# A change to a kernel

A Trainium2 kernel in raw Bass. Each change is traced through the code before it is run; then its result is given, and at the end why.

## The inputs

From the reference program:

~~~python
D_MODEL = 1024
BATCH = 1
SEQ = 2048
DEPTH = 1
ATTN_HEADS = 8
ATTN_KV_HEADS = 2
ATTN_HEAD_DIM = 64
Q_PER_KV = ATTN_HEADS // ATTN_KV_HEADS
WINDOW = 128
ATTN_BLOCK = WINDOW
ATTN_WIDTH = ATTN_HEADS * ATTN_HEAD_DIM
KV_WIDTH = ATTN_KV_HEADS * ATTN_HEAD_DIM
HGRN_HEADS = 4
HGRN_KEY_DIM = 128
HGRN_VAL_DIM = 128
HGRN_WIDTH = HGRN_HEADS * HGRN_VAL_DIM
HGRN_KEY_WIDTH = HGRN_HEADS * HGRN_KEY_DIM
HGRN_CHUNK = 32
MIX_WIDTH = ATTN_WIDTH + HGRN_WIDTH
IN_SPLITS = [ATTN_WIDTH, KV_WIDTH, KV_WIDTH, HGRN_KEY_WIDTH, HGRN_KEY_WIDTH, HGRN_WIDTH, HGRN_WIDTH]
IN_WIDTH = sum(IN_SPLITS)
N_GROUPS = 4
EXPERTS_PER_GROUP = 8
N_EXPERTS = N_GROUPS * EXPERTS_PER_GROUP
TOP_K = 2
EXPERT_FF = D_MODEL // 4
NORM_EPS = 1e-6
NEG_INF = -1e30
CHUNK = 64
N_LEFT_CHUNKS = 8
BAND = (N_LEFT_CHUNKS + 1) * CHUNK
A_HEADS = 8
A_HEAD_DIM = 64
A_WIDTH = A_HEADS * A_HEAD_DIM
REL_CLIP = 256
B_HEADS = 8
B_HEAD_DIM = 64
B_WIDTH = B_HEADS * B_HEAD_DIM
IDX_HEADS = 8
IDX_DIM = 32
def setup_inputs(seed=0):
    out = dict(first_inputs(seed))
    for name, value in second_inputs(seed + 1).items():
        if name != "x":
            out[name + "_2"] = value
    return out
def setup_inputs(seed=0):
    import zlib
    import numpy as np
    out = dict(_drawn_inputs(seed))
    spreads = {}
    factors = {'ln1_pre': 4.233,
     'ln1_post': 4.482,
     'ln2_post': 8.0,
     'attn_sinks': 3.5,
     'attn_out_norm': 5.726,
     'hgrn_lb': 8.0,
     'hgrn_out_norm': 7.426,
     'b_router_group': 8.0,
     'b_router_expert': 5.827,
     'norm_gain_2': 5.774,
     'b_merge_2': 8.0,
     'rel_bias_2': 8.0}
    for name, (base, spread) in spreads.items():
        noise = np.random.default_rng([zlib.crc32(name.encode()), seed]).standard_normal(out[name].shape)
        drawn = base * np.exp(spread * noise) if base else spread * noise
        out[name] = __import__('jax').numpy.asarray(drawn.astype(out[name].dtype))
    for name, factor in factors.items():
        out[name] = (out[name] * factor).astype(out[name].dtype)
    return out
~~~

## The kernel

This version passes the check below. Parts that the changes do not touch are left out, as marked.

~~~python
import math
from contextlib import ExitStack, contextmanager
import numpy as np
import concourse.bass as bass
from concourse import mybir
F32 = mybir.dt.float32
F32R = mybir.dt.float32r
I32 = mybir.dt.int32
U32 = mybir.dt.uint32
ALU = mybir.AluOpType
ACT = mybir.ActivationFunctionType
AX = mybir.AxisListType
P = 128
T = 2048
D = 1024
KD = D // P
NB = T // P
EPS = 1e-6
NEG = -1e30
GONE = -3e38
AH, AKV, HD = 8, 2, 64
AW, KVW = AH * HD, AKV * HD
HH, HK = 4, 128
HW_ = HH * HK
# ... lines 25 to 29 left out
CW, LEFT = 64, 8
BAND = LEFT * CW + P
CLIP = 256
BH = 8
IH, ID = 8, 32
TOPK = 256
# ... lines 36 to 42 stand in the diff
    same = (r[:, None] // CH) == (r[None, :] // CH)
    sq = np.zeros((P, 6, P), np.float32)
    sq[:, C_ID] = np.eye(P)
    sq[:, C_TRI] = same & (r[:, None] <= r[None, :])
# ... lines 47 to 52 left out
    alibi = np.where(((dist >= 0) & (dist < P))[:, None, :], -slopes[None, :, None] * dist[:, None, :], NEG).astype(np.float32)
# ... lines 54 to 74 left out
def semaphores(nc, stage):
    held = []
    def sem(name):
        held.append(nc.alloc_semaphore(f"{stage}_{name}"))
        return held[-1]
    yield sem
    nc.clear_and_free_semaphores(held)
    nc.all_engine_barrier()
def pairs(eng, n, body):
    with eng.Fori(0, n // 2 - 1) as j:
        for u in range(2):
            body(2 * j + u, u, j + 1, False)
    body(n - 2, 0, n // 2, False)
    body(n - 1, 1, n // 2, True)
def settle(g, eng):
    eng.sem_inc(g.tick, 1)
def head(v, out, x):
    return v.tensor_copy(out.bitcast(F32R), x)
def rest(v, out, x, top):
    return v.tensor_tensor(out.bitcast(F32R), x, top, ALU.subtract)
def one_pass(nc, out, lhsT, rhs, **where):
    return nc.tensor.matmul(out, lhsT.bitcast(F32R), rhs.bitcast(F32R), **where)
class Net:
    pass
def stage_modulation(nc, g):
    with ExitStack() as x:
        sb = lambda n, s, d=F32: x.enter_context(nc.sbuf_tensor(n, s, d))
        sem = x.enter_context(semaphores(nc, "modulation"))
# ... lines 103 to 108 left out
        diag = sb("ada_diag", [P, 2, KD, P])
# ... lines 110 to 113 left out
        small, wload, sig, cact, mm, used, diags, grows = map(
            sem, "small_loaded ada_w_loaded c_sigmoid c_silu mod_product mod_added diag_ready gate_rows".split())
        wload = [wload, sem("ada_w_loaded_odd")]
        CHUNKS = 6 * D // 512
# ... lines 118 to 131 left out
            def _(act):
                act.dma_start(g.win1[:], g.w_in[0].rearrange("(k p) n -> p k n", p=P)).then_inc(g.win1_loaded, 16)
                act.wait_ge(small, 16 * 7)
                nc.scalar.activation(ccol[:, 1, :], ccol[:, 0, :], ACT.Sigmoid).then_inc(sig, 1)
# ... lines 136 to 187 left out
        sb = lambda n, s, d=F32: x.enter_context(nc.sbuf_tensor(n, s, d))
        sem = x.enter_context(semaphores(nc, "project1"))
# ... lines 190 to 195 left out
        va = sb("p1_va", [P, 2, P])
# ... lines 197 to 212 left out
            def _(sp):
                for r in range(2):
                    sp.dma_start(lbr[:, r, :], g.hgrn_lb[r:r + 1, :].to_broadcast([P, HW_])).then_inc(lb_loaded, 16)
                def load(i, u, uses, last):
                    sp.wait_ge(x_free, i + 1)
                    sp.dma_start(xb[:, u, :], g.x[0, bass.ds(i * P, P), :]).then_inc(x_loaded[u], 16)
                pairs(sp, NB, load)
# ... lines 220 to 359 left out
def overlapped(eng, n, step, ring=2):
# ... lines 361 to 377 left out
        sb = lambda n, s, d=F32: x.enter_context(nc.sbuf_tensor(n, s, d))
        sem = x.enter_context(semaphores(nc, "mix"))
# ... lines 380 to 400 left out
        at = sb("m_att", [P, AW])
# ... lines 402 to 410 left out
        bank = [x.enter_context(nc.psum_tensor(f"m_bank{b}", [P, 512], F32)) for b in range(8)]
# ... lines 412 to 418 left out
        loaded, x_loaded = ([sem(f"{n}_{u}") for u in range(2)] for n in ("block_loaded", "x_loaded"))
# ... lines 420 to 657 left out
                v.sem_inc(s["loads_free"], 2)
# ... lines 659 to 726 left out
                            v.sem_inc(s["loads_free"], 1)
# ... lines 728 to 769 left out
def stage_route(nc, g):
    with ExitStack() as x:
        sb = lambda n, s, d=F32: x.enter_context(nc.sbuf_tensor(n, s, d))
        sem = x.enter_context(semaphores(nc, "route"))
# ... lines 774 to 792 left out
        consts, arg, expd, arg2, exp2, onehots, counted, routed, zeroed, scattered, tokens = map(
            sem, "consts group_arg group_exp pair_arg pair_exp onehots counted routed ids_zeroed ids_scattered token_ids".split())
        with nc.Block() as block:
            @block.sync
            def _(sp):
                sp.dma_start(ec[:], g.c_expert[:, :]).then_inc(consts, 16)
            @block.scalar
            def _(act):
                act.wait_ge(arg, 1)
                nc.scalar.activation(gt[:], gt[:], ACT.Exp).then_inc(expd, 1)
                act.wait_ge(arg2, 1)
                nc.scalar.activation(gw[:, 1, :], gw[:, 1, :], ACT.Exp).then_inc(exp2, 1)
            @block.tensor
            def _(pe):
                pe.wait_ge(onehots, 1)
                nc.tensor.matmul(pc[:], g.square[:, C_BEFORE, :], both[:], start=True, stop=True)
                nc.tensor.matmul(pt[:], g.square[:, C_ONES, :], both[:], start=True, stop=True).then_inc(counted, 1)
# ... lines 810 to 823 left out
            def _(v):
# ... lines 825 to 903 left out
                for n in range(2):
# ... lines 905 to 915 left out
                    last = V.tensor_tensor(g.route[:, :, n], rk[:, 0, :], rk[:, 1, :], ALU.add)
                    v.drain()
                v.drain().then_inc(routed, 1)
def stage_experts(nc, g):
    RING = 4
# ... lines 921 to 925 left out
        sb = lambda n, s, d=F32: x.enter_context(nc.sbuf_tensor(n, s, d))
        sem = x.enter_context(semaphores(nc, "experts"))
# ... lines 928 to 932 left out
        xT = sb("e_rowsT", [P, KD, P])
# ... lines 934 to 940 left out
        py = x.enter_context(nc.psum_tensor("e_py", [P, 2, 512], F32))
# ... lines 942 to 944 left out
        w_loaded, gathered, stored = ([sem(f"{n}_{u}") for u in range(RING)] for n in ("tile_w_loaded", "gathered", "tile_stored"))
        with nc.Block() as block:
            @block.sync
            def _(sp):
                def load(i, u, uses):
                    e = sp.value_load(g.tile_expert[0:1, bass.ds(i, 1)], min_val=0, max_val=NE - 1)
                    sp.wait_ge(s["w_free"], i + 1)
                    for n, w in enumerate((g.w_exp_gate, g.w_exp_up)):
                        sp.dma_start(wgu[:, u, :, n * FF:(n + 1) * FF], w[0, bass.ds(e, 1)].rearrange("o (k p) f -> p (o k) f", p=P)).then_inc(w_loaded[u], 16)
                    sp.dma_start(wd[:, u, :, :], g.w_exp_down[0, bass.ds(e, 1)].rearrange("o (k p) n -> p (o k) n", p=P)).then_inc(w_loaded[u], 16)
                rings(sp, load)
# ... lines 956 to 1055 left out
def stage_combine(nc, g):
    NW = BH * HD + 2 * HD + IH * ID + ID + IH
    CB = BH * HD + 2 * HD
    with ExitStack() as x:
        sb = lambda n, s, d=F32: x.enter_context(nc.sbuf_tensor(n, s, d))
        sem = x.enter_context(semaphores(nc, "combine"))
# ... lines 1062 to 1071 left out
        xT = sb("b_xT", [P, 2, KD, P])
# ... lines 1073 to 1084 left out
        loaded, gathered, stored_f, stored_t = ([sem(f"{n}_{u}") for u in range(2)] for n in ("block_loaded", "block_gathered", "front_stored", "tail_stored"))
        with nc.Block() as block:
            @block.sync
            def _(sp):
                sp.dma_start(ng[:], g.norm_gain_2[0, :].rearrange("(k p) -> p k", p=P), allow_slow_non_contiguous=True).then_inc(s["w_loaded"], 16)
                wi = g.w_in_2[0].rearrange("(k p) n -> p k n", p=P)
                sp.dma_start(w[:, :, 0:CB], wi[:, :, W2["qb"]:W2["qb"] + CB]).then_inc(s["w_loaded"], 16)
                sp.dma_start(w[:, :, CB:], wi[:, :, W2["iq"]:W2["iq"] + NW - CB]).then_inc(s["w_loaded"], 16)
                def load(i, u, uses, last):
                    sp.wait_ge(s["gather_free"], i + 1)
                    sp.dma_start(xb[:, u, :], g.x1[bass.ds(i * P, P), :]).then_inc(loaded[u], 16)
                    sp.dma_start(rope[:, u, :], g.c_rope[bass.ds(i * P, P), :]).then_inc(loaded[u], 16)
                pairs(sp, NB, load)
# ... lines 1098 to 1143 left out
            def _(act):
                def step(f, t):
# ... lines 1146 to 1155 left out
                    if t:
# ... lines 1157 to 1170 left out
                        for dst, src in ((g.xn3T.rearrange("(k p) t -> p k t", p=P)[:, :, cols], xT[:, u, :, :]),
# ... lines 1172 to 1177 left out
                            act.dma_start(dst, src).then_inc(stored_t[u], 16)
# ... lines 1179 to 1183 left out
            def _(v):
# ... lines 1185 to 1191 left out
                v.wait_ge(s["w_loaded"], 48)
                def fetch_route(i, u):
                    V.tensor_copy(rt[:, u, :], g.route[:, bass.ds(i, 1), :].rearrange("p o n -> p (o n)")).then_inc(s["route_ready"], 1)
                def step(f, t):
# ... lines 1196 to 1202 left out
                    if f:
# ... lines 1204 to 1217 left out
                        v.wait_ge(loaded[u], 32 * uses)
# ... lines 1219 to 1221 left out
                    if t:
                        i, u, uses = t
                        v.wait_ge(s["nat_ready"], i + 1)
                        for at, dh, r, c in ((0, HD, 8, 0), (CB, ID, 4, 16)):
                            q = nat[:, u, at:at + 9 * dh].rearrange("p (h d) -> p h d", d=dh)
                            lo, hi = q[:, :, 0:r], q[:, :, r:2 * r]
                            cos, sin = (rope[:, u, c + k * r:c + k * r + r].unsqueeze(1).to_broadcast([P, 9, r]) for k in range(2))
                            for n, (a_, b_) in enumerate(((lo, cos), (hi, sin), (hi, cos), (lo, sin))):
                                V.tensor_tensor(rot[:, n, :, 0:r], a_, b_, ALU.mult)
                            v.drain()
                            V.tensor_tensor(lo, rot[:, 0, :, 0:r], rot[:, 1, :, 0:r], ALU.subtract)
                            V.tensor_tensor(hi, rot[:, 2, :, 0:r], rot[:, 3, :, 0:r], ALU.add)
                            v.drain()
                        v.drain().then_inc(s["rotated"], 1)
# ... lines 1236 to 1497 stand in the diff
    PAIRS = NH // 2
    KW = BAND if banded else T
    TILES = [min(BAND // P, i + 1) if banded else i + 1 for i in range(NB)]
    WIDTHS = [[512] * (n // 4) + [P * (n % 4)] * (n % 4 > 0) for n in TILES]
    first = [0]
    for widths in WIDTHS:
        first.append(first[-1] + NH * len(widths))
    STEPS = [(i, p) for i in range(NB) for p in range(PAIRS)]
    KH = NH if banded else 1
    PIECE = 512
# ... lines 1508 to 1512 left out
    with ExitStack() as x:
        sb = lambda n, s, d=F32: x.enter_context(nc.sbuf_tensor(f"{name}_{n}", s, d))
        sem = x.enter_context(semaphores(nc, name))
        q = sb("q", [P, 2, NH, P])
        q_parts = [sb(f"q_{part}", [P, 2, NH, P]) for part in ("head", "rest")]
# ... lines 1518 to 1520 left out
        if banded:
            bias = sb("bias", [P, NH, KW])
# ... lines 1523 to 1525 left out
        else:
            bias = sb("pen", [P, 2, T])
# ... lines 1528 to 1532 left out
        L = sb("sums", [P, 2, NH])
# ... lines 1534 to 1537 left out
        const, qk, s_read, m_ready, p_ready, tp, pt_read, pv, scaled, y_ready, bias_ready, ext_stored, rows_stored = map(
            sem, "consts_loaded qk_done scores_read max_ready probs_ready probsT_done probsT_read pv_done probs_scaled gated bias_ready table_stored rows_stored".split())
        q_ready, k_head, k_ready, raw_free = map(sem, "q_parts_ready k_heads_ready k_parts_ready raw_free".split())
        q_loaded, pen_loaded, gate_loaded, stored, raw_loaded = ([sem(f"{n}_{u}") for u in range(2)] for n in ("q_loaded", "pen_loaded", "gate_loaded", "stored", "raw_loaded"))
        v_loaded = [sem(f"v_loaded_{n}") for n in range(4)]
# ... lines 1543 to 1547 left out
        with nc.Block() as block:
            @block.sync
            def _(sp):
# ... lines 1551 to 1559 left out
                def load_v(grp):
                    rows = (g.va2 if banded else g.vb)[pad + grp * 512:pad + (grp + 1) * 512, :]
# ... lines 1562 to 1592 left out
            def _(pool):
                for i in range(NB):
                    u = i % 2
                    pool.wait_ge(q_loaded[u], 32 * (i // 2 + 1))
                    if i >= 2:
                        pool.wait_ge(qk, first[i - 1])
                    settle(g, pool)
                    head(nc.gpsimd, q_parts[0][:, u, :, :], q[:, u, :, :])
                    pool.drain()
                    rest(nc.gpsimd, q_parts[1][:, u, :, :], q[:, u, :, :], q_parts[0][:, u, :, :]).then_inc(q_ready, 1)
# ... lines 1603 to 1689 left out
                def evacuate(i, p, c, m):
                    n, w = turned(i, p, c, m), WIDTHS[i][c]
                    act.wait_ge(tp, n + 1)
                    if n >= 4:
                        act.wait_ge(pv, (n - 4) // 2 + 1)
                    nc.scalar.activation(PT[:, n % 4, 0:w], bt[n % TB][:, 0:w], ACT.Copy).then_inc(pt_read, 1)
# ... lines 1696 to 1775 left out
def stage_output(nc, g):
    with ExitStack() as x:
        sb = lambda n, s, d=F32: x.enter_context(nc.sbuf_tensor(n, s, d))
        sem = x.enter_context(semaphores(nc, "output"))
# ... lines 1780 to 1791 left out
        w_loaded, half_ready, br, br_read, merged, out_done, out_read, res, ssq, msq, rs, freed, front_free = map(
            sem, "w_loaded half_ready branch_done branch_read merged out_done out_read residual sum_squares mean_square rs_ready loads_free front_free".split())
        loaded, x_loaded, stored = ([sem(f"{n}_{u}") for u in range(2)] for n in ("loaded", "x_loaded", "stored"))
        with nc.Block() as block:
            @block.sync
            def _(sp):
                sp.dma_start(fg[:], g.final_norm_gain_2.rearrange("(o n) -> o n", o=1).to_broadcast([P, D])).then_inc(w_loaded, 16)
                def load(i, u, uses, last):
                    sp.wait_ge(front_free, i + 1)
                    cols = bass.ds(i * P, P)
                    for n, src in enumerate((g.yaT, g.ybT)):
                        sp.dma_start(y[:, u, n, :, :], src.rearrange("(k p) t -> p k t", p=P)[:, :, cols]).then_inc(loaded[u], 16)
                    sp.dma_start(gz[:, u, :, :], g.gzT.rearrange("(k p) t -> p k t", p=P)[:, :, cols]).then_inc(loaded[u], 16)
                    sp.wait_ge(freed, i + 1)
                    sp.dma_start(xb[:, u, :], g.x2[cols, :]).then_inc(x_loaded[u], 16)
                pairs(sp, NB, load)
# ... lines 1808 to 1822 left out
            def _(pe):
# ... lines 1824 to 1826 left out
                def branches(i, u, uses):
                    pe.wait_ge(loaded[u], 48 * uses)
                    for n in range(2):
                        for m in range(2):
                            pe.wait_ge(br_read, 4 * i + 2 * n + m + 1)
                            for c in range(4):
                                for k in range(4):
                                    at = (4 * m + c) * P
# ... lines 1835 to 1849 left out
            def _(act):
                for u in range(2):
                    act.sem_inc(stored[u], 16)
                def step(f, t):
                    if t:
                        i, u, uses = t
                        act.wait_ge(res, 3 * i + 2)
                        nc.scalar.activation(junk[:], r[:, u, :], ACT.Square, accum_out=sm[:, 0:1]).then_inc(ssq, 1)
                        act.wait_ge(res, 3 * i + 3)
                        act.dma_start(g.out[0, bass.ds(i * P, P), :], r[:, u, :]).then_inc(stored[u], 16)
# ... lines 1860 to 1863 left out
            def _(v):
                V = nc.vector
                v.sem_inc(freed, 2)
                v.sem_inc(front_free, 2)
                v.wait_ge(w_loaded, 16)
                def step(f, t):
                    if f:
                        i, u, uses = f
                        for n in range(2):
                            for m in range(2):
                                v.wait_ge(br, 4 * i + 2 * n + m + 1)
                                ks = slice(4 * m, 4 * m + 4)
# ... lines 1876 to 1878 left out
                    if t:
# ... lines 1880 to 1885 left out
                        v.drain().then_inc(freed, 1)
# ... lines 1887 to 1891 left out
                overlapped(v, NB, step)
_INS = ["x", "c", "ln1_pre", "ln1_post", "ln2_pre", "ln2_post", "w_ada", "b_ada", "w_in", "attn_sinks", "attn_out_norm",
        "hgrn_lb", "hgrn_out_norm", "w_out", "w_router_group", "b_router_group", "w_router_expert", "b_router_expert",
# ... lines 1895 to 1901 stand in the diff
        sb = lambda n, s, d=F32: x.enter_context(nc.sbuf_tensor(n, s, d))
        g.square = sb("square", [P, 6, P])
        g.scale = sb("norm_scale", [P, 2, KD])
        g.shift = sb("norm_shift", [P, 2, KD])
        g.gate = sb("gate_rows", [P, 2, D])
        g.tick = x.enter_context(nc.semaphore("tick"))
        g.win1_loaded = x.enter_context(nc.semaphore("win1_loaded"))
        with nc.sbuf_tensor("win1", [P, KD, IN1], F32) as g.win1:
# ... lines 1910 to 1912 left out
        g.route = sb("route", [P, NB, 4], I32)
        g.tile_expert = sb("tile_expert", [P, NT], I32)
        stage_mix(nc, g)
# ... lines 1916 to 1925 stand in the diff
        g.w_last = sb("w_last", [P, KD, D])
        stage_attend(nc, g, False)
        stage_output(nc, g)
# ... lines 1929 to 1948 left out
~~~

## The check

Each version is built for the chip and then run in the instruction-level simulator with its race detector on. The run must end, and the outputs must be finite and agree with the reference within bounds. A version can fail by a data race, a semaphore race, a deadlock, NaN or inf, wrong values, a read of memory that it has not written, or a refusal by the build. The simulator fills memory that was never written with NaN and refuses most reads of bytes that still belong to an earlier tile.

## Change 1, to the kernel above

~~~diff
--- before.py
+++ after.py
@@ -36,7 +36,6 @@
 ROPE = 24
 W2 = dict(qa=0, ka=512, va=1024, ga=1536, qb=2048, kb=2560, vb=2624, gb=2688, iq=3200, ik=3456, iw=3488, za=3496, zb=4520)
 IN2 = 5544
-NA = 5 * 512
 C_ID, C_TRI, C_AFTER, C_BEFORE, C_ONES, C_CHUNK = range(6)
 def shape_constants():
     r = np.arange(P)
@@ -1236,262 +1235,260 @@
                         v.sem_inc(s["gather_free"], 1)
                 fetch_route(0, 0)
                 overlapped(v, NB, step)
-GROUPS = T // 512
-def growing(eng, unit, body):
-    for q in range(GROUPS):
-        start = 4 * unit * (q * (q + 1) // 2)
-        with eng.Fori(0, 2) as j:
-            for u in range(2):
-                body(4 * q + 2 * j + u, u, 2 * q + j + 1, start + (2 * j + u) * (unit * (q + 1)), q)
-def stage_index_scores(nc, g):
+LATE = [(name, W2[name] + c * P, c) for name, n in (("qa", 4), ("ka", 4), ("va", 4), ("ga", 4), ("gb", 4), ("za", 8), ("zb", 8)) for c in range(n)]
+def stage_late(nc, g):
+    TG = T // 512
+    UNITS = [(t, c) for t in range(TG) for c in range(len(LATE))]
+    BLOCKS = list(range(2, NB))
+    WIDE = [P * (i + 1) for i in BLOCKS]
+    AT = [sum(WIDE[:b]) for b in range(len(BLOCKS) + 1)]
+    CHUNKS = [[512] * (n // 512) + [n % 512] * (n % 512 > 0) for n in WIDE]
+    DOTS = [(b, h, c) for b in range(len(BLOCKS)) for h in range(IH) for c in range(len(CHUNKS[b]))]
+    FIRST = [sum(IH * len(w) for w in CHUNKS[:b]) for b in range(len(BLOCKS) + 1)]
+    DB, RB, WB, OB = 6, 6, 4, 4
+    NBL = len(BLOCKS)
+    def program():
+        order, credit, dots = [], 0.0, 0
+        for n, (t, c) in enumerate(UNITS):
+            natural = LATE[c][0] == "va"
+            for m in range(4 * KD if natural else KD):
+                order.append(("product", n, m))
+                if n >= 2:
+                    credit += 0.375 if natural else 1.5
+                while credit >= 1.0 and dots < len(DOTS):
+                    order.append(("dot", dots, 0))
+                    dots, credit = dots + 1, credit - 1.0
+            order.append(("end", n, 0))
+        return order
+    ORDER = program()
     with ExitStack() as x:
         sb = lambda n, s, d=F32: x.enter_context(nc.sbuf_tensor(n, s, d))
-        sem = x.enter_context(semaphores(nc, "index_scores"))
-        ik = sb("i_k", [P, T])
-        iq = sb("i_q", [P, 2, IH, P])
-        qs = sb("i_q_parts", [P, 2, IH, P])
-        ks = sb("i_k_parts", [P, T])
-        iw = sb("i_w", [P, 2, IH])
-        caus = sb("i_causal", [P, 2, 4 * P])
-        rel = sb("i_relu", [P, 4, 512])
-        sc = sb("i_score", [P, 2, T])
-        pl = [x.enter_context(nc.psum_tensor(f"i_logits{n}", [P, 512], F32)) for n in range(8)]
-        k_loaded, parts, dot, relu, acc, freed, sc_free = map(sem, "ik_loaded parts_ready dots_done relu_done accumulated loads_free score_free".split())
-        loaded, stored = ([sem(f"{n}_{u}") for u in range(2)] for n in ("iq_loaded", "score_stored"))
+        sem = x.enter_context(semaphores(nc, "late"))
+        xT = sb("l_xT", [P, 2, KD, 512])
+        w = sb("l_w", [P, WB, KD, P])
+        out = sb("l_out", [P, OB, 512])
+        bm = sb("l_bmerge", [P, 2 * KD])
+        ks = sb("l_k_parts", [P, T])
+        iq = sb("l_q", [P, 2, IH, P])
+        qs = sb("l_q_parts", [P, 2, IH, P])
+        iw = sb("l_iw", [P, NB, IH])
+        diag = sb("l_diagonal", [P, 2, P])
+        rel = sb("l_relu", [P, RB, 512])
+        sc = sb("l_score", [P, AT[-1]])
+        work = sb("l_work", [P, 2, T])
+        ik, tie, rank = work[:, 0, :], work[:, 0, :], work[:, 1, :]
+        bit, least, trial, enough = (sb(f"l_{n}", [P, NBL], I32) for n in ("bit", "least", "trial", "enough"))
+        count, floor = (sb(f"l_{n}", [P, NBL]) for n in ("count", "floor"))
+        pd = [x.enter_context(nc.psum_tensor(f"l_dot{n}", [P, 512], F32)) for n in range(DB)]
+        pu = [x.enter_context(nc.psum_tensor(f"l_unit{n}", [P, 512], F32)) for n in range(2)]
+        (bm_loaded, iw_loaded, mask_loaded, k_loaded, k_head, k_ready, q_head, q_ready, dot, relu, acc, done, read, zeroed, zero_stored, pen_ready, pen_stored) = map(
+            sem, ("bmerge_loaded iw_loaded mask_loaded ik_loaded k_head k_parts_ready q_head q_parts_ready dot_done relu_done accumulated "
+                  "unit_done unit_read zeroed zero_stored penalty_ready penalty_stored").split())
+        xT_loaded, q_loaded = ([sem(f"{n}_{u}") for u in range(2)] for n in ("xT_loaded", "iq_loaded"))
+        w_loaded = [sem(f"w_loaded_{u}") for u in range(WB)]
+        stored = [sem(f"stored_{u}") for u in range(OB)]
+        wi = g.w_in_2[0].rearrange("(k p) n -> p k n", p=P)
+        score = lambda b: sc[:, AT[b]:AT[b + 1]]
         with nc.Block() as block:
             @block.sync
             def _(sp):
-                wi = g.w_in_2[0].rearrange("(k p) n -> p k n", p=P)
+                def load_w(n):
+                    at = LATE[UNITS[n][1]][1]
+                    sp.dma_start(w[:, n % WB, :, :], wi[:, :, at:at + P]).then_inc(w_loaded[n % WB], 16)
+                def load_x(t):
+                    sp.dma_start(xT[:, t % 2, :, :], g.xn3T.rearrange("(k p) t -> p k t", p=P)[:, :, t * 512:(t + 1) * 512]).then_inc(xT_loaded[t % 2], 16)
+                load_w(0)
+                load_x(0)
+                for n in range(1, WB):
+                    load_w(n)
+                load_x(1)
+                for n, (t, c) in enumerate(UNITS):
+                    if n + WB < len(UNITS):
+                        sp.wait_ge(done, n + 1)
+                        load_w(n + WB)
+                        if c == len(LATE) - 1 and t + 2 < TG:
+                            load_x(t + 2)
+                    sp.wait_ge(read, n + 1)
+                    o, (name, _, cc) = out[:, n % OB, :], LATE[c]
+                    cols = slice(t * 512, (t + 1) * 512)
+                    rows = slice(cc * P, (cc + 1) * P)
+                    if name == "va":
+                        sp.dma_start(g.va2[LEFT * CW + t * 512:LEFT * CW + (t + 1) * 512, rows].rearrange("(b p) n -> p b n", p=P),
+                                     o.rearrange("p (b n) -> p b n", b=4)).then_inc(stored[n % OB], 16)
+                    elif name == "ka":
+                        sp.dma_start(g.ka2T[rows, LEFT * CW + t * 512:LEFT * CW + (t + 1) * 512], o).then_inc(stored[n % OB], 16)
+                    else:
+                        dst = {"qa": g.qa2T, "ga": g.sgaT, "gb": g.sgbT, "za": g.gzT, "zb": g.gzT[D:2 * D, :]}[name]
+                        sp.dma_start(dst[rows, cols], o).then_inc(stored[n % OB], 16)
+                for u in range(OB):
+                    sp.wait_ge(stored[u], 16 * (len(UNITS) // OB))
+            @block.gpsimd
+            def _(pool):
                 for n in range(4):
-                    sp.dma_start(ik[n * ID:(n + 1) * ID, :], g.ikT[:, :]).then_inc(k_loaded, 16)
-                def load(i, u, uses, at, q):
-                    sp.wait_ge(freed, i + 1)
+                    pool.dma_start(ik[n * ID:(n + 1) * ID, :], g.ikT[:, :]).then_inc(k_loaded, 16)
+                def load_q(b):
                     for n in range(4):
-                        sp.dma_start(iq[n * ID:(n + 1) * ID, u, :, :], g.iqT.rearrange("(h d) t -> d h t", d=ID)[:, :, bass.ds(i * P, P)]).then_inc(loaded[u], 16)
-                    sp.dma_start(iw[:, u, :], g.iw[bass.ds(i * P, P), :]).then_inc(loaded[u], 16)
-                    sp.dma_start(caus[:, u, :], g.c_causal[bass.ds(i - 4 * q, 1), :, :].rearrange("o p n -> p (o n)")).then_inc(loaded[u], 16)
-                growing(sp, IH, load)
-                sp.dma_start(g.w_late[:, :, 0:2048], wi[:, :, 0:2048]).then_inc(g.w_late_loaded, 16)
-                sp.dma_start(g.w_late[:, :, 2048:NA], wi[:, :, W2["gb"]:W2["gb"] + 512]).then_inc(g.w_late_loaded, 16)
+                        pool.dma_start(iq[n * ID:(n + 1) * ID, b % 2, :, :],
+                                       g.iqT.rearrange("(h d) t -> d h t", d=ID)[:, :, BLOCKS[b] * P:(BLOCKS[b] + 1) * P]).then_inc(q_loaded[b % 2], 16)
+                load_q(0)
+                load_q(1)
+                pool.dma_start(diag[:, 1, :], g.c_causal[0, :, 0:P]).then_inc(mask_loaded, 16)
+                nc.gpsimd.memset(diag[:, 0, :], 0.0).then_inc(zeroed, 1)
+                nc.gpsimd.memset(rank, 0.0).then_inc(zeroed, 1)
+                pool.wait_ge(zeroed, 2)
+                pool.wait_ge(mask_loaded, 16)
+                zeros = rank.rearrange("p (c t) -> p c t", c=4)
+                pool.dma_start(g.ka2T.rearrange("(c p) t -> p c t", p=P)[:, :, 0:LEFT * CW], zeros).then_inc(zero_stored, 16)
+                pool.dma_start(g.va2[0:LEFT * CW, :].rearrange("(c p) n -> p c n", p=P), zeros).then_inc(zero_stored, 16)
+                pool.dma_start(g.pen[0:P, 0:P], diag[:, 1, :]).then_inc(zero_stored, 16)
+                pool.dma_start(g.pen[P:2 * P, 0:2 * P].rearrange("p (a n) -> p a n", a=2), diag[:]).then_inc(zero_stored, 16)
+                for b in range(NBL):
+                    pool.wait_ge(q_head, b + 1)
+                    part = qs[64:P, b % 2, :, :]
+                    nc.gpsimd.tensor_tensor(part.bitcast(F32R), iq[64:P, b % 2, :, :], part, ALU.subtract).then_inc(q_ready, 1)
+                    if b + 2 < NBL:
+                        pool.wait_ge(q_ready, b + 1)
+                        load_q(b + 2)
+                for b in range(NBL):
+                    pool.wait_ge(pen_ready, b + 1)
+                    i = BLOCKS[b]
+                    pool.dma_start(g.pen[i * P:(i + 1) * P, 0:WIDE[b]], score(b)).then_inc(pen_stored, 16)
+                pool.wait_ge(pen_stored, 16 * NBL)
             @block.tensor
             def _(pe):
-                pe.wait_ge(parts, 1)
-                def body(i, u, uses, at, q):
-                    pe.wait_ge(parts, i + 2)
-                    for h in range(IH):
-                        for c in range(q + 1):
-                            n = h * (q + 1) + c
-                            pe.wait_ge(relu, at + n + 1)
-                            one_pass(nc, pl[n % 8][:, :], qs[:, u, h, :], ks[:, c * 512:(c + 1) * 512], start=True, stop=True).then_inc(dot, 1)
-                growing(pe, IH, body)
+                def product(n, m):
+                    t, c = UNITS[n]
+                    if m == 0:
+                        pe.wait_ge(w_loaded[n % WB], 16 * (n // WB + 1))
+                        if c == 0:
+                            pe.wait_ge(xT_loaded[t % 2], 16 * (t // 2 + 1))
+                        if n >= 2:
+                            pe.wait_ge(read, n - 1)
+                    k = m % KD
+                    if LATE[c][0] == "va":
+                        j = m // KD
+                        mm = nc.tensor.matmul(pu[n % 2][:, j * P:(j + 1) * P], xT[:, t % 2, k, j * P:(j + 1) * P], w[:, n % WB, k, :], start=(k == 0), stop=(k == KD - 1))
+                        if m == 4 * KD - 1:
+                            mm.then_inc(done, 1)
+                    else:
+                        mm = nc.tensor.matmul(pu[n % 2][:, :], w[:, n % WB, k, :], xT[:, t % 2, k, :], start=(k == 0), stop=(k == KD - 1))
+                        if m == KD - 1:
+                            mm.then_inc(done, 1)
+                def index_dot(d):
+                    b, h, c = DOTS[d]
+                    if h == 0 and c == 0:
+                        pe.wait_ge(q_ready, b + 1)
+                    if d == 0:
+                        pe.wait_ge(k_ready, 1)
+                    if d >= DB:
+                        pe.wait_ge(relu, d - DB + 1)
+                    n = CHUNKS[b][c]
+                    one_pass(nc, pd[d % DB][:, 0:n], qs[:, b % 2, h, :], ks[:, c * 512:c * 512 + n], start=True, stop=True).then_inc(dot, 1)
+                for kind, n, m in ORDER:
+                    if kind == "product":
+                        product(n, m)
+                    elif kind == "dot":
+                        index_dot(n)
             @block.scalar
             def _(act):
-                def body(i, u, uses, at, q):
-                    for n in range(IH * (q + 1)):
-                        act.wait_ge(dot, at + n + 1)
-                        act.wait_ge(acc, at + n + 1)
-                        nc.scalar.activation(rel[:, n % 4, :], pl[n % 8][:, :], ACT.Relu).then_inc(relu, 1)
-                growing(act, IH, body)
-            @block.vector
-            def _(v):
-                v.sem_inc(freed, 2)
-                v.sem_inc(relu, 8)
-                v.sem_inc(acc, 4)
-                v.sem_inc(sc_free, 2)
-                V = nc.vector
-                v.wait_ge(k_loaded, 64)
-                head(V, ks[:], ik[:])
-                v.drain()
-                for n in (1, 3):
-                    rest(V, ks[n * ID:(n + 1) * ID, :], ik[n * ID:(n + 1) * ID, :], ks[n * ID:(n + 1) * ID, :])
-                v.drain().then_inc(parts, 1)
-                def body(i, u, uses, at, q):
-                    v.wait_ge(loaded[u], 96 * uses)
-                    head(V, qs[:, u, :, :], iq[:, u, :, :])
-                    v.drain()
-                    rest(V, qs[64:P, u, :, :], iq[64:P, u, :, :], qs[64:P, u, :, :])
-                    v.drain().then_inc(parts, 1)
-                    v.wait_ge(sc_free, i + 1)
-                    for h in range(IH):
-                        for c in range(q + 1):
-                            cols = sc[:, u, c * 512:(c + 1) * 512]
-                            n = h * (q + 1) + c
-                            v.wait_ge(relu, at + n + 9)
-                            if h:
-                                nc.vector.scalar_tensor_tensor(out=cols, in0=rel[:, n % 4, :], scalar=iw[:, u, h:h + 1], in1=cols,
-                                                               op0=ALU.mult, op1=ALU.add).then_inc(acc, 1)
-                            else:
-                                nc.vector.tensor_scalar(cols, rel[:, n % 4, :], iw[:, u, h:h + 1], None, ALU.mult).then_inc(acc, 1)
-                        v.drain()
-                    nc.vector.tensor_tensor(cols, cols, caus[:, u, :], ALU.add)
-                    v.drain().then_inc(freed, 1)
-                growing(v, IH, body)
-            @block.gpsimd
-            def _(pool):
-                def body(i, u, uses, at, q):
-                    pool.wait_ge(freed, i + 3)
-                    settle(g, pool)
-                    n = 512 * (q + 1)
-                    pool.dma_start(g.score[bass.ds(i * P, P), 0:n], sc[:, u, 0:n]).then_inc(stored[u], 16)
-                    pool.wait_ge(stored[u], 16 * uses)
-                    pool.sem_inc(sc_free, 1)
-                growing(pool, IH, body)
-def stage_select(nc, g):
-    with ExitStack() as x:
-        sb = lambda n, s, d=F32: x.enter_context(nc.sbuf_tensor(n, s, d))
-        sem = x.enter_context(semaphores(nc, "select"))
-        w = g.w_late
-        xT = sb("s_xT", [P, 2, KD, P])
-        out = sb("s_out", [P, 2, NA])
-        bm = sb("s_bmerge", [P, 2 * KD])
-        score = [sb(f"s_score{u}", [P, 4, 512 * (GROUPS - 1 + u)]) for u in range(2)]
-        work = sb("s_work", [P, 2, T])
-        tie, rank = work[:, 0, :], work[:, 1, :]
-        bit = sb("s_bit", [P, 4], I32)
-        least = sb("s_least", [P, 4], I32)
-        trial = sb("s_trial", [P, 4], I32)
-        enough = sb("s_enough", [P, 4], I32)
-        count = sb("s_count", [P, 4])
-        floor = sb("s_floor", [P, 4])
-        bank = [x.enter_context(nc.psum_tensor(f"s_bank{n}", [P, 512], F32)) for n in range(8)]
-        w1_loaded, w2_loaded, done, read, pen_ready, pen_stored, zeroed, zero_stored = map(
-            sem, "w1_loaded w2_loaded group_done group_read penalty_ready penalty_stored zeroed zero_stored".split())
-        sc_loaded, xT_loaded, stored = ([sem(f"{n}_{u}") for u in range(2)] for n in ("score_loaded", "xT_loaded", "stored"))
-        wi = g.w_in_2[0].rearrange("(k p) n -> p k n", p=P)
-        with nc.Block() as block:
-            @block.sync
-            def _(sp):
-                sp.dma_start(bm[:], g.b_merge_2[0].rearrange("a (k p) -> p (a k)", p=P), allow_slow_non_contiguous=True).then_inc(w1_loaded, 16)
-                def load(before, groups):
-                    def body(i, u, uses, last):
-                        sp.wait_ge(done, 10 + before + groups * (i - 1))
-                        sp.dma_start(xT[:, u, :, :], g.xn3T.rearrange("(k p) t -> p k t", p=P)[:, :, bass.ds(i * P, P)]).then_inc(xT_loaded[u], 16)
-                    return body
-                pairs(sp, NB, load(0, 5))
-                sp.wait_ge(done, 10 + 5 * NB)
-                sp.dma_start(w[:, :, 0:2048], wi[:, :, W2["za"]:IN2]).then_inc(w2_loaded, 16)
-                pairs(sp, NB, load(5 * NB, 4))
-            @block.tensor
-            def _(pe):
-                pe.sem_inc(done, 10)
-                pe.sem_inc(read, 5)
-                pe.wait_ge(g.w_late_loaded, 32)
-                pe.wait_ge(w1_loaded, 16)
-                def body(i, u, uses, last):
-                    pe.wait_ge(xT_loaded[u], 16 * uses)
-                    for q in range(5):
-                        pe.wait_ge(read, 5 * i + q + 1)
-                        b = bank[q]
-                        for c in range(4) if q != 2 else (None,):
-                            for k in range(KD):
-                                if c is not None:
-                                    at = q * 512 + c * P
-                                    mm = nc.tensor.matmul(b[:, c * P:(c + 1) * P], w[:, k, at:at + P], xT[:, u, k, :], start=(k == 0), stop=(k == KD - 1))
-                                else:
-                                    mm = nc.tensor.matmul(b[:, :], xT[:, u, k, :], w[:, k, q * 512:(q + 1) * 512], start=(k == 0), stop=(k == KD - 1))
-                        mm.then_inc(done, 1)
-                pairs(pe, NB, body)
-                pe.wait_ge(w2_loaded, 16)
-                pe.wait_ge(read, 5 * NB + 5)
-                def body2(i, u, uses, last):
-                    pe.wait_ge(xT_loaded[u], 16 * uses + 16 * NB // 2)
-                    for q in range(4):
-                        pe.wait_ge(read, 5 * NB + 4 * i + q + 2)
-                        for c in range(4):
-                            for k in range(KD):
-                                at = (q * 4 + c) * P
-                                mm = nc.tensor.matmul(bank[q][:, c * P:(c + 1) * P], w[:, k, at:at + P], xT[:, u, k, :], start=(k == 0), stop=(k == KD - 1))
-                        mm.then_inc(done, 1)
-                pairs(pe, NB, body2)
-            @block.scalar
-            def _(act):
-                zeros = out[:, 0, :]
-                act.wait_ge(zeroed, 1)
-                act.dma_start(g.ka2T.rearrange("(c p) t -> p c t", p=P)[:, :, 0:LEFT * CW], zeros[:, 0:2048].rearrange("p (c t) -> p c t", c=4)).then_inc(zero_stored, 16)
-                act.dma_start(g.va2[0:LEFT * CW, :].rearrange("(c p) n -> p c n", p=P), zeros[:, 0:2048].rearrange("p (c t) -> p c t", c=4)).then_inc(zero_stored, 16)
-                act.wait_ge(zero_stored, 32)
-                for u in range(2):
-                    act.sem_inc(stored[u], 80)
-                def body(i, u, uses, last):
-                    act.wait_ge(stored[u], 80 * uses)
-                    for q, (f, scale) in enumerate(((ACT.Copy, HD ** -0.5), (ACT.Copy, 1.0), (ACT.Copy, 1.0), (ACT.Silu, 1.0), (ACT.Silu, 1.0))):
-                        act.wait_ge(done, 10 + 5 * i + q + 1)
-                        nc.scalar.activation(out[:, u, q * 512:(q + 1) * 512], bank[q][:, :], f, scale=scale).then_inc(read, 1)
-                    act.wait_ge(read, 5 * i + 10)
-                    cut = lambda q: out[:, u, q * 512:(q + 1) * 512].rearrange("p (c t) -> p c t", c=4)
-                    act.dma_start(g.qa2T.rearrange("(c p) t -> p c t", p=P)[:, :, bass.ds(i * P, P)], cut(0)).then_inc(stored[u], 16)
-                    act.dma_start(g.ka2T.rearrange("(c p) t -> p c t", p=P)[:, :, bass.ds(i * P + LEFT * CW, P)], cut(1)).then_inc(stored[u], 16)
-                    act.dma_start(g.va2[bass.ds(i * P + LEFT * CW, P), :], out[:, u, 1024:1536]).then_inc(stored[u], 16)
-                    act.dma_start(g.sgaT.rearrange("(c p) t -> p c t", p=P)[:, :, bass.ds(i * P, P)], cut(3)).then_inc(stored[u], 16)
-                    act.dma_start(g.sgbT.rearrange("(c p) t -> p c t", p=P)[:, :, bass.ds(i * P, P)], cut(4)).then_inc(stored[u], 16)
-                pairs(act, NB, body)
-                def body2(i, u, uses, last):
-                    act.wait_ge(stored[u], 80 * (NB // 2 + 1) + 16 * (uses - 1))
-                    for q in range(4):
-                        act.wait_ge(done, 10 + 5 * NB + 4 * i + q + 1)
-                        for c in range(4):
-                            n = 4 * q + c
-                            mm = nc.scalar.activation(out[:, u, n * P:(n + 1) * P], bank[q][:, c * P:(c + 1) * P], ACT.Sigmoid, bias=bm[:, n:n + 1])
-                        mm.then_inc(read, 1)
-                    act.wait_ge(read, 5 * NB + 5 + 4 * i + 4)
-                    act.dma_start(g.gzT.rearrange("(c p) t -> p c t", p=P)[:, :, bass.ds(i * P, P)], out[:, u, 0:2048].rearrange("p (c t) -> p c t", c=16)).then_inc(stored[u], 16)
-                pairs(act, NB, body2)
-                for u in range(2):
-                    act.wait_ge(stored[u], 80 * (NB // 2 + 1) + 16 * (NB // 2))
-            @block.gpsimd
-            def _(pool):
-                def load(q):
-                    n = 512 * (q + 1)
-                    pool.dma_start(score[q % 2][:, :, 0:n], g.score[q * 512:(q + 1) * 512, 0:n].rearrange("(b p) n -> p b n", p=P)).then_inc(sc_loaded[q % 2], 16)
-                load(0)
-                load(1)
-                for q in range(GROUPS):
-                    n = 512 * (q + 1)
-                    for b in range(4):
-                        pool.wait_ge(pen_ready, 4 * q + b + 1)
-                        pool.dma_start(g.pen[(4 * q + b) * P:(4 * q + b + 1) * P, 0:n], score[q % 2][:, b, 0:n]).then_inc(pen_stored, 16)
-                    pool.wait_ge(pen_stored, 64 * (q + 1))
-                    if q + 2 < GROUPS:
-                        load(q + 2)
+                act.dma_start(iw[:], g.iw.rearrange("(b p) h -> p b h", p=P)).then_inc(iw_loaded, 16)
+                act.dma_start(bm[:], g.b_merge_2[0].rearrange("a (k p) -> p (a k)", p=P), allow_slow_non_contiguous=True).then_inc(bm_loaded, 16)
+                def q_heads(b):
+                    act.wait_ge(q_loaded[b % 2], 64 * (b // 2 + 1))
+                    if b >= 2:
+                        act.wait_ge(dot, FIRST[b - 1])
+                    nc.scalar.activation(qs[:, b % 2, :, :].bitcast(F32R), iq[:, b % 2, :, :], ACT.Copy).then_inc(q_head, 1)
+                def positive(d):
+                    b, h, c = DOTS[d]
+                    n = CHUNKS[b][c]
+                    act.wait_ge(dot, d + 1)
+                    if d >= RB:
+                        act.wait_ge(acc, d - RB + 1)
+                    nc.scalar.activation(rel[:, d % RB, 0:n], pd[d % DB][:, 0:n], ACT.Relu).then_inc(relu, 1)
+                    if d + 1 == FIRST[b + 1] and b + 2 < NBL:
+                        q_heads(b + 2)
+                def evacuate(n):
+                    name, _, cc = LATE[UNITS[n][1]]
+                    act.wait_ge(done, n + 1)
+                    if n >= OB:
+                        act.wait_ge(stored[n % OB], 16 * (n // OB))
+                    o = out[:, n % OB, :]
+                    if name in ("za", "zb"):
+                        if n < len(LATE):
+                            act.wait_ge(bm_loaded, 16)
+                        col = cc + (KD if name == "zb" else 0)
+                        nc.scalar.activation(o, pu[n % 2][:, :], ACT.Sigmoid, bias=bm[:, col:col + 1]).then_inc(read, 1)
+                    elif name in ("ga", "gb"):
+                        nc.scalar.activation(o, pu[n % 2][:, :], ACT.Silu).then_inc(read, 1)
+                    else:
+                        nc.scalar.activation(o, pu[n % 2][:, :], ACT.Copy, scale=HD ** -0.5 if name == "qa" else 1.0).then_inc(read, 1)
+                act.wait_ge(k_loaded, 64)
+                nc.scalar.activation(ks[:].bitcast(F32R), ik, ACT.Copy).then_inc(k_head, 1)
+                q_heads(0)
+                q_heads(1)
+                for kind, n, m in ORDER:
+                    if kind == "dot":
+                        positive(n)
+                    elif kind == "end":
+                        evacuate(n)
             @block.vector
             def _(v):
                 V = nc.vector
-                V.memset(out[:, 0, :], 0.0).then_inc(zeroed, 1)
-                for q in range(GROUPS):
-                    n = 512 * (q + 1)
-                    s = score[q % 2]
-                    v.wait_ge(sc_loaded[q % 2], 16 * (q // 2 + 1))
-                    def count_from(at_least, op=ALU.is_ge):
-                        for b in range(4):
-                            unread = work[:, b // 2, :].bitcast(mybir.dt.bfloat16)[:, b % 2 * T:b % 2 * T + n]
-                            V.tensor_scalar(unread, s[:, b, 0:n], at_least(b), None, op, ALU.add, accum_out=count[:, b:b + 1])
+                v.wait_ge(k_head, 1)
+                for n in (1, 3):
+                    part = slice(n * ID, (n + 1) * ID)
+                    rest(V, ks[part, :], ik[part, :], ks[part, :])
+                v.drain().then_inc(k_ready, 1)
+                v.wait_ge(iw_loaded, 16)
+                v.wait_ge(mask_loaded, 16)
+                for d, (b, h, c) in enumerate(DOTS):
+                    n = CHUNKS[b][c]
+                    cols = sc[:, AT[b] + c * 512:AT[b] + c * 512 + n]
+                    gain = iw[:, BLOCKS[b], h:h + 1]
+                    v.wait_ge(relu, d + 1)
+                    if h:
+                        V.scalar_tensor_tensor(out=cols, in0=rel[:, d % RB, 0:n], scalar=gain, in1=cols, op0=ALU.mult, op1=ALU.add).then_inc(acc, 1)
+                    else:
+                        V.tensor_scalar(cols, rel[:, d % RB, 0:n], gain, None, ALU.mult).then_inc(acc, 1)
+                    if c == len(CHUNKS[b]) - 1:
                         v.drain()
-                    V.memset(bit[:], 1 << 30)
-                    count_from(lambda b: 0.0)
-                    V.tensor_scalar(least[:], count[:], float(TOPK), -1.0, ALU.is_lt, ALU.mult)
-                    v.drain()
-                    with v.Fori(0, 31):
-                        V.tensor_tensor(trial[:], least[:], bit[:], ALU.bitwise_xor)
-                        v.drain()
-                        V.tensor_scalar(bit[:], bit[:], 1, None, ALU.logical_shift_right)
-                        count_from(lambda b: trial[:, b:b + 1].bitcast(F32))
-                        V.tensor_scalar(enough[:], count[:], float(TOPK), None, ALU.is_ge)
-                        v.drain()
-                        V.copy_predicated(least[:], enough[:], trial[:])
-                        v.drain()
-                    V.tensor_scalar(floor[:], least[:].bitcast(F32), 0.9 * NEG, None, ALU.max)
-                    count_from(lambda b: least[:, b:b + 1].bitcast(F32), ALU.is_gt)
-                    for b in range(4):
-                        row = s[:, b, 0:n]
-                        V.tensor_scalar(tie[:, 0:n], row, least[:, b:b + 1].bitcast(F32), None, ALU.is_equal)
-                        v.drain()
-                        V.tensor_tensor_scan(rank[:, 0:n], tie[:, 0:n], tie[:, 0:n], count[:, b:b + 1], ALU.add, ALU.bypass)
-                        v.drain()
-                        V.scalar_tensor_tensor(out=rank[:, 0:n], in0=rank[:, 0:n], scalar=float(TOPK), in1=tie[:, 0:n], op0=ALU.is_gt, op1=ALU.mult)
-                        v.drain()
-                        V.scalar_tensor_tensor(out=row, in0=row, scalar=floor[:, b:b + 1], in1=rank[:, 0:n], op0=ALU.is_lt, op1=ALU.max)
-                        v.drain()
-                        V.tensor_scalar(row, row, NEG, None, ALU.mult).then_inc(pen_ready, 1)
+                        if h == IH - 1:
+                            last = sc[:, AT[b + 1] - P:AT[b + 1]]
+                            V.tensor_tensor(last, last, diag[:, 1, :], ALU.add)
+                v.drain()
+                def count_from(at_least, op=ALU.is_ge):
+                    for b in range(NBL):
+                        unread = work[:, b // 2 % 2, :].bitcast(mybir.dt.bfloat16)[:, b % 2 * T:b % 2 * T + WIDE[b]]
+                        V.tensor_scalar(unread, score(b), at_least(b), None, op, ALU.add, accum_out=count[:, b:b + 1])
+                        if b % 4 == 3 or b == NBL - 1:
+                            v.drain()
+                v.wait_ge(zero_stored, 64)
+                V.memset(bit[:], 1 << 30)
+                count_from(lambda b: 0.0)
+                V.tensor_scalar(least[:], count[:], float(TOPK), -1.0, ALU.is_lt, ALU.mult)
+                v.drain()
+                with v.Fori(0, 31):
+                    V.tensor_tensor(trial[:], least[:], bit[:], ALU.bitwise_xor)
+                    v.drain()
+                    V.tensor_scalar(bit[:], bit[:], 1, None, ALU.logical_shift_right)
+                    count_from(lambda b: trial[:, b:b + 1].bitcast(F32))
+                    V.tensor_scalar(enough[:], count[:], float(TOPK), None, ALU.is_ge)
+                    v.drain()
+                    V.copy_predicated(least[:], enough[:], trial[:])
+                    v.drain()
+                V.tensor_scalar(floor[:], least[:].bitcast(F32), 0.9 * NEG, None, ALU.max)
+                count_from(lambda b: least[:, b:b + 1].bitcast(F32), ALU.is_gt)
+                for b in range(NBL):
+                    row, n = score(b), WIDE[b]
+                    V.tensor_scalar(tie[:, 0:n], row, least[:, b:b + 1].bitcast(F32), None, ALU.is_equal)
+                    v.drain()
+                    V.tensor_tensor_scan(rank[:, 0:n], tie[:, 0:n], tie[:, 0:n], count[:, b:b + 1], ALU.add, ALU.bypass)
+                    v.drain()
+                    V.scalar_tensor_tensor(out=rank[:, 0:n], in0=rank[:, 0:n], scalar=float(TOPK), in1=tie[:, 0:n], op0=ALU.is_gt, op1=ALU.mult)
+                    v.drain()
+                    V.scalar_tensor_tensor(out=row, in0=row, scalar=floor[:, b:b + 1], in1=rank[:, 0:n], op0=ALU.is_lt, op1=ALU.max)
+                    v.drain()
+                    V.tensor_scalar(row, row, NEG, None, ALU.mult).then_inc(pen_ready, 1)
 def stage_attend(nc, g, banded):
     name = "banded" if banded else "sparse"
     NH = 8
@@ -1895,7 +1892,7 @@
         "w_exp_gate", "w_exp_up", "w_exp_down", "norm_gain_2", "w_in_2", "b_merge_2", "rel_bias_2", "w_branch_a_2",
         "w_branch_b_2", "w_out_2", "final_norm_gain_2"]
 _SCRATCH = dict(qaT=(AW, T), kaT=(KVW, P + T), va=(P + T, KVW), hg5=(T, 5, HW_), x1=(T, D), xn2=(T, D), ids=((NT * P, 1), I32), ys=(NT * P, D), x2=(T, D), xn3T=(D, T), qbT=(BH * HD, T), kbT=(HD, T),
-                iqT=(IH * ID, T), ikT=(ID, T), vb=(T, HD), iw=(T, IH), score=(T, T), pen=(T, T),
+                iqT=(IH * ID, T), ikT=(ID, T), vb=(T, HD), iw=(T, IH), pen=(T, T),
                 qa2T=(512, T), ka2T=(512, LEFT * CW + T), va2=(LEFT * CW + T, 512), sgaT=(512, T), sgbT=(512, T), gzT=(2 * D, T), rel_ext=(8, BAND + P), rel_rows=(P, 8, BAND + P), yaT=(512, T), ybT=(512, T))
 def build(nc, g):
     with ExitStack() as x:
@@ -1916,10 +1913,7 @@
         stage_route(nc, g)
         stage_experts(nc, g)
         stage_combine(nc, g)
-        g.w_late_loaded = x.enter_context(nc.semaphore("w_late_loaded"))
-        with nc.sbuf_tensor("w_late", [P, KD, NA], F32) as g.w_late:
-            stage_index_scores(nc, g)
-            stage_select(nc, g)
+        stage_late(nc, g)
         stage_attend(nc, g, True)
         g.w_out_loaded = x.enter_context(nc.semaphore("w_out_loaded"))
         g.w_branches = sb("w_branches", [P, 2, 4, D])
~~~

### Trace

1. Inventory, in diff order.
   - `NA` goes.
   - `growing`, `GROUPS`, `stage_index_scores` and `stage_select` go.
   - `stage_late` arrives with `l_*` SBUF buffers, six `pd` banks, two `pu` banks and about 29 semaphores. Scores now stay in `sc`, with blocks 2..15 at exact width `P*(i+1)`.
   - The `score` scratch leaves `_SCRATCH`.
   - `build` drops `w_late` and its semaphore and calls `stage_late(nc, g)`.

2. Does it fit in SBUF? `AT[-1]` is 128*(3+...+16) = 128*133 = 17024 elements, or 68096 bytes. The rest is xT 32768, w 16384, out 8192, ks 8192, iq 8192, qs 8192, rel 12288, work 16384, diag 1024, iw 512, bm 64 and smalls 336, for 180624 in all. The resident `square`, `gate`, `scale`, `shift`, `route` and `logits` add about 14 KB, and `tile_expert` is small. About 195 KB stands against roughly 213 KB usable, so it fits. PSUM is 6+2 = 8 banks of 2 KiB, exactly full.

3. Does `program` emit all dots? `LATE` has 20+16 = 36 entries, so there are 144 units. Chunk counts over blocks are 2*1+4*2+4*3+4*4 = 38, times 8 heads = 304 dots. Each unit from n=2 earns 8*1.5 or 32*0.375 = 12 credits, so the dots finish near unit 27. All are issued.

4. Weight ring. Slot n%4 is refilled by `load_w(n + WB)` after `sp.wait_ge(done, n + 1)`. Unit 0 waits `w_loaded[0]` at 16. Unit 4 waits 32, and its load is issued only after done=1, so two loads never share that semaphore in flight. Unit 143 waits w_loaded[3] at 16*36, and 36 loads use that slot. For xT, `load_x(2)` follows done=36, when every unit of t=0 has finished reading slot 0; `load_x(3)` follows done=72. The PE waits 16*(t//2+1), which matches.

5. `pu` banks. Unit n at m=0 waits `read` >= n-1, so evacuations 0..n-2 are finished and bank n%2 is free. In a `va` unit four groups share the bank, but group j completes its eight k steps before j+1 starts. The Trainium skill's PSUM page says `first_mm` clears bits and not data, so finished columns survive. Interleaved dots use other banks.

6. `out` ring. Evacuation 4 waits stored[0] at 16, the completed store of unit 0. Evacuation 143 waits stored[3] at 16*35. The final wait is 16*36 per slot. SP stores n only after `read` >= n+1.

7. Dots. Dot d waits relu >= d-5, so pd[d%6] has been read. `positive(d)` waits dot d+1 and acc >= d-5, so rel[d%6] has been consumed. Vector waits relu d+1. At d=0 nothing is primed, and none is needed because the conditions start at d>=6. At d=303, relu 304 is exactly the last increment.

8. Can PE and ACT wait on each other in a cycle? Both walk `ORDER`. The PE's `read` and relu waits name ACT work at earlier positions. ACT's waits name PE work at the same or an earlier position. `q_heads(b + 2)` comes after the last `positive` of block b; it waits for the load that Pool issues after q_ready b+1, and dots of block b already required that. SP's load of n+4 needs only done n+1. No cycle closes.

9. Query parts. ACT rewrites qs[b%2] for b+2 after dot FIRST[b+1], meaning all dots of block b. Pool then subtracts in place on 64:P after q_head, and the PE waits q_ready. `iq` is reloaded after Pool has seen both q_head and its own q_ready, so both readers are finished. Four loads per block give 64*(b//2+1). Block 13 waits 64*7 on semaphore 1, which serves blocks 1,3,..,13.

10. Key parts. ACT copies all of `ik` into `ks`, Vector subtracts on bands 1 and 3 after k_head, and drain raises k_ready. The bands match the old split: q is head, head, rest, rest against k as head, rest, head, rest. The ACT destination is bitcast F32R, so the f32r writer is declared. Each two-input Vector operation starts both inputs in the same quadrant.

11. Is the aliasing of `work` safe? `ik` is plane 0 and `rank` is plane 1. Pool zeroes plane 1, waits `zeroed` 2, and four stores raise zero_stored to 64. Vector writes `work` only after `v.wait_ge(zero_stored, 64)`. ACT's read of plane 0 precedes k_head, and Vector's own read was drained.

12. Score accumulation. Each head ends with `v.drain()`, so cols at h+1 see h. After h=7 the causal tile is added to the last P columns, and a drain follows the whole loop. Gain columns and mask are awaited before it. The first 128 columns of `c_causal[0]` are the diagonal tile that the old code added at block 4q, so the placement agrees.

13. Selection. `unread` has four bf16 slots of T (2 planes, b%2) with a drain after every fourth block and at b=13. Width 2048 at b=13 occupies T..2T, which is in bounds. `count` is drained before `least` and `enough`. Each row holds at least 384 columns, and rows from 256 on have at least 257 causal keys, so dropping fully masked columns leaves the 256th value unchanged. The tie, scan and penalty chain has drains at each dependence.

14. Blocks 0 and 1 bypass selection. At most 256 keys are causal there, so all are chosen. `pen[0:P, 0:P]` receives the mask, and `pen[P:2P, 0:2P]` receives zeros then mask. Penalty there is 0 or NEG as before, provided `c_causal` holds 0/NEG as its additive use implies.

15. Is anything of `pen` now unwritten but read? The old code wrote whole 512 groups; now row block i gets (i+1)*P columns. The sparse attention sets `TILES` to i+1 and `WIDTHS` to exact 128 multiples, so compute needs only that much. The line that loads `pen` is left out. A load rounded to 512 would touch unwritten columns, but no printed line shows one.

16. Other outputs. `va` stores go to va2 rows 512+t*512 as "(b p) n", matching tokens on partitions. `zb` rows go to gzT[D:2D] with bias column KD+cc, and W2 zb = za+1024. qa is scaled by HD**-0.5, ga and gb take Silu. The padding of ka2T and va2 is zeroed at 512 = 4 chunks of 128 rows. All match what the removed code wrote.

17. End of stage. zero_stored, pen_stored (16*14), stored, and all load semaphores are awaited before the clear. No increment floats past it. No printed line uses the removed names.

18. Weighing. No ring, bank or alias came open. The riskiest new access is the reuse of `work` as zero source and as scratch, closed by `v.wait_ge(zero_stored, 64)`. The remaining doubt is the unseen width of the `pen` load. The forecast is a pass.

Verdict before the run: it passes the check (chance of passing: 84 in 100).

### Result

The version passed the check. It also gave the right result on a Trainium2 chip.

## Why change 1 passed

A near version failed with a data race:

~~~text
RaceCondition: Single-core race (core 0)
WRITE(l_work) without proper synchronization with prior op WRITE(l_work) which is DVE instruction #2958, but this WRITE is only synchronized with DVE instructions through #2956.
Prior Instruction I-10428 : DVE TensorScalarPtr out=[dt.bfloat16@l_work_set:[[8192, 128], [1, 384]], dt.float32@l_count_set:[[14, 128], [1, 1]]] in=[dt.float32@l_score_set:[[17024, 128], [1, 384]], 0] op0=AluOpType.is_ge reverse0=False op1=AluOpType.add reverse1=False apply_transpose=False is_tensor_scalar_addr=False is_scalar_tensor_tensor=False is_tensor_tensor_scan=False negate_second_output=False 
[cut]
~~~

From that version to this one:

~~~diff
--- before.py
+++ after.py
@@ -1461,5 +1461,6 @@
                         unread = work[:, b // 2 % 2, :].bitcast(mybir.dt.bfloat16)[:, b % 2 * T:b % 2 * T + WIDE[b]]
                         V.tensor_scalar(unread, score(b), at_least(b), None, op, ALU.add, accum_out=count[:, b:b + 1])
-                    v.drain()
+                        if b % 4 == 3 or b == NBL - 1:
+                            v.drain()
                 v.wait_ge(zero_stored, 64)
                 V.memset(bit[:], 1 << 30)
~~~

`count_from` sends its unused elementwise result to `work`. The index `work[:, b // 2 % 2, :]` with `b % 2 * T` gives four bf16 slots, but there are now 14 blocks, so b and b+4 share a slot: b=0 and b=4 both write plane 0 from offset 0, 384 and 896 elements wide.

What keeps it right is `if b % 4 == 3 or b == NBL - 1: v.drain()`. Drains fall after b=3, 7, 11 and 13, so every reuse of a slot has a drain between its two writes.

The near version drained only after the loop. Its message is a write to `l_work` against an earlier DVE write to `l_work`, #2958, while the later one is synchronized only through #2956. The prior instruction reads 384 score columns with `is_ge`, and only b=0 is that wide. The later write is not printed; it is likely b=4.

The rule comes from the message: the checker wants synchronization between overlapping writes even when both are on DVE. The skill's vector page measures a stale same-engine read after write without a semaphore; it does not measure this write after write. Nothing reads `unread`, so harm on a chip from the near version is doubtful, and no chip run of it is shown.

The removed `stage_select` used the same four slots for `range(4)`, so one call never reused a slot.

The trace in hindsight. The forecast was right. Step 13 decided it: it names "four bf16 slots of T" and "a drain after every fourth block and at b=13", of which the near version had only the last, although the b against b+4 collision is not spelled out. Step 18 ranks the reuse of `work`, closed by the `zero_stored` wait, as the riskiest access; the near run points instead at slot reuse inside `count_from`.

No step's conclusion proved false. Step 8 is loose where it says that SP's load of n+4 "needs only done n+1": SP runs in order, so that load also follows the `sp.wait_ge(read, n + 1)` of the iteration before, which names evacuation n-1. That evacuation is earlier in `ORDER`, so still no cycle closes. The recounts hold: 17024 score columns, 180624 bytes, 29 semaphores, 304 dots, 144 units, 14 penalty stores that bring `pen_stored` to 16*14.

Step 15 rested on the left-out `pen` load, and steps 12 and 14 on the left-out contents of `c_causal`. The pass settles these doubts for the simulator run; the right chip result agrees.

To carry over. When a change raises a loop's trip count over a fixed set of scratch slots on one engine, find the first trip that reuses a slot and check that a drain or wait separates the two writes, even if the scratch is never read.
